# A change to a kernel

A Trainium2 kernel in raw Bass. Each change is traced through the code before it is run; then its result is given, and at the end why.

## The inputs

From the reference program:

~~~python
D_MODEL = 1024
BATCH = 1
SEQ = 1024
DEPTH = 1
DEC_BATCH = 8
DEC_SEQ = 4
PAST_LEN = 2048
PAGE_SIZE = 128
MLA_HEADS = 8
QK_NOPE_DIM = 64
QK_ROPE_DIM = 32
QK_HEAD_DIM = QK_NOPE_DIM + QK_ROPE_DIM
V_HEAD_DIM = 64
Q_LORA = 384
KV_LORA = 256
MLA_WIDTH = MLA_HEADS * V_HEAD_DIM
ROPE_THETA = 10000.0
SM_SCALE = QK_HEAD_DIM ** -0.5
Q_BLOCK = 128
POOL_WINDOWS = (2, 4, 8, 16)
POOL_GROUPS = len(POOL_WINDOWS)
POOL_WIDTH = D_MODEL // 2
POOL_GROUP_DIM = POOL_WIDTH // POOL_GROUPS
POOL_STATE = max(POOL_WINDOWS) - 1
MIX_WIDTH = MLA_WIDTH + POOL_WIDTH
IN_WIDTH = Q_LORA + KV_LORA + QK_ROPE_DIM + POOL_WIDTH
PEER_HEADS = 8
N_KEYS = 128
N_EXPERTS = N_KEYS * N_KEYS
PEER_TOPK = 16
PEER_KEY_DIM = 256
PEER_HALF = PEER_KEY_DIM // 2
PEER_BLOCK = 128
EPS = 1e-6
kernel_name = "hybrid_mla_pool_peer_step"
_drawn_inputs = setup_inputs
def setup_inputs(seed: int = 0) -> dict:
    key = jax.random.key(seed)
    ks = jax.random.split(key, 32)
    f32 = jnp.float32
    n_pages = PAST_LEN // PAGE_SIZE
    used = DEC_BATCH * n_pages
    n_phys = used + max(used // 4, 1)
    def nrm(k, shape, scale):
        return jax.random.normal(k, shape, f32) * scale
    def gain(k, n):
        return 1.0 + 0.05 * jax.random.normal(k, (n,), f32)
    page_table = jax.random.permutation(ks[5], n_phys)[:used].reshape(DEC_BATCH, n_pages).astype(jnp.int32)
    return {
        'x_prompt': nrm(ks[0], (BATCH, SEQ, D_MODEL), 1.0),
        'x_sample': nrm(ks[1], (DEC_BATCH, DEC_SEQ, D_MODEL), 1.0),
        'cache_kv_latent': nrm(ks[2], (n_phys, PAGE_SIZE, KV_LORA), 1.0),
        'cache_k_rope': nrm(ks[3], (n_phys, PAGE_SIZE, QK_ROPE_DIM), 1.0),
        'state_pool': nrm(ks[4], (DEC_BATCH, POOL_STATE, POOL_WIDTH), 1.0),
        'page_table': page_table,
        'g_attn': gain(ks[6], D_MODEL),
        'w_in': nrm(ks[7], (D_MODEL, IN_WIDTH), D_MODEL ** -0.5),
        'g_q_lat': gain(ks[8], Q_LORA),
        'w_q_up': nrm(ks[9], (Q_LORA, MLA_HEADS * QK_HEAD_DIM), Q_LORA ** -0.5),
        'g_kv_lat': gain(ks[10], KV_LORA),
        'g_q_nope': gain(ks[11], QK_NOPE_DIM),
        'g_q_rope': gain(ks[12], QK_ROPE_DIM // 2),
        'g_k_nope': gain(ks[13], QK_NOPE_DIM),
        'g_k_rope': gain(ks[14], QK_ROPE_DIM // 2),
        'w_uk': nrm(ks[15], (KV_LORA, MLA_HEADS, QK_NOPE_DIM), KV_LORA ** -0.5),
        'w_uv': nrm(ks[16], (KV_LORA, MLA_HEADS, V_HEAD_DIM), KV_LORA ** -0.5),
        'w_pool': nrm(ks[17], (POOL_GROUPS, POOL_GROUP_DIM, POOL_GROUP_DIM), POOL_GROUP_DIM ** -0.5),
        'pool_scale': gain(ks[18], POOL_WIDTH),
        'w_o': nrm(ks[19], (MIX_WIDTH, D_MODEL), MIX_WIDTH ** -0.5),
        'g_ffn': gain(ks[20], D_MODEL),
        'w_pq': nrm(ks[21], (D_MODEL, PEER_HEADS * PEER_KEY_DIM), D_MODEL ** -0.5),
        'peer_keys': nrm(ks[22], (PEER_HEADS, 2, N_KEYS, PEER_HALF), PEER_HALF ** -0.5),
        'peer_u': nrm(ks[23], (N_EXPERTS, D_MODEL), D_MODEL ** -0.5),
        'peer_v': nrm(ks[24], (N_EXPERTS, D_MODEL), 0.5),
    }
def setup_inputs(seed=0):
    import zlib
    import numpy as np
    out = dict(_drawn_inputs(seed))
    spreads = {}
    factors = {'g_q_lat': 4.287,
     'g_q_nope': 3.82,
     'g_q_rope': 6.869,
     'g_k_nope': 4.545,
     'g_k_rope': 5.041}
    for name, (base, spread) in spreads.items():
        noise = np.random.default_rng([zlib.crc32(name.encode()), seed]).standard_normal(out[name].shape)
        drawn = base * np.exp(spread * noise) if base else spread * noise
        out[name] = __import__('jax').numpy.asarray(drawn.astype(out[name].dtype))
    for name, factor in factors.items():
        out[name] = (out[name] * factor).astype(out[name].dtype)
    return out
~~~

## The kernel

This version passes the check below. Parts that the changes do not touch are left out, as marked.

~~~python
from contextlib import ExitStack
import numpy as np
import concourse.bass as bass
from concourse import mybir
F32 = mybir.dt.float32
F32R = mybir.dt.float32r
U32 = mybir.dt.uint32
I32 = mybir.dt.int32
ALU = mybir.AluOpType
ACT = mybir.ActivationFunctionType
AX = mybir.AxisListType.X
P = 128
D = 1024
KD = D // P
SEQ = 1024
DEC_B, DEC_S = 8, 4
NS = DEC_B * DEC_S
NT = SEQ + NS
TILES = SEQ // P + 1
PT_TILES = SEQ // P
NPAD = TILES * P
PAST = 2048
PAGES = PAST // P
H = 8
NOPE, ROPE, VD = 64, 32, 64
HD = NOPE + ROPE
HALF = ROPE // 2
QL, KVL = 384, 256
QT, CT = QL // P, KVL // P
PW = 512
G4 = 4
WINDOWS = (2, 4, 8, 16)
PSTATE = 15
IN_W = QL + KVL + ROPE + PW
EPS = 1e-6
SM = HD ** -0.5
NK = 128
# ... lines 38 to 44 stand in the diff
NB = 2
TD = DT // NB
GT = 68
GB = DT // GT
PICKS = H * TOPK
RING_G = 5
NEG = -3.0e38
def with_sems(nc, ctx, names, tag=""):
    sems = {n: nc.alloc_semaphore(tag + n) for n in names.split()}
    def release():
        nc.clear_and_free_semaphores(list(sems.values()))
        nc.all_engine_barrier()
    ctx.callback(release)
    return sems
def after(eng, sem, value):
    if isinstance(value, int) and value <= 0:
        return
    eng.wait_ge(sem, value)
class Gather:
    def __init__(self, nc, ctx, a):
        def sb(name, shape, dt=F32):
            return ctx.enter_context(nc.sbuf_tensor(name, shape, dt))
        self.tables = {"u": a["u_rows"], "v": a["v"].rearrange("i j d -> (i j) d")}
        self.got = [sb(f"x_got{k}", [P, D]) for k in range(RING_G)]
        self.y = [sb(f"x_y{g}", [P, D]) for g in range(TA)]
        self.hidden = sb("x_hidden", [P, TG, PICKS])
        self.gate = sb("x_gate", [P, TG, PICKS])
        self.expert = sb("x_expert", [P, TG, PICKS], U32)
        names = " ".join(f"x_got{k}" for k in range(RING_G))
        self.s = with_sems(nc, ctx, names + " x_used x_gelu x_zero x_w")
        self.order = []
        self.fetched = self.stepped = 0
        self.last = {}
        self.ready = 0
        self.planned = 0
    def plan(self, count):
        self.planned = min(self.planned + count, len(self.order))
        return self.planned + RING_G
    def fetch(self, pool, through):
        s = self.s
        for n in range(self.fetched, min(through, len(self.order))):
            phase, g, k = self.order[n]
            after(pool, s["x_used"], n - RING_G + 1)
            pool.indirect_dma_start(
                out=self.got[n % RING_G][:], out_offset=None, in_=self.tables[phase],
                in_offset=bass.IndirectOffsetOnAxis(ap=self.expert[:, g, k:k + 1], axis=0),
            ).then_inc(s[f"x_got{n % RING_G}"], 16)
            self.fetched = n + 1
    def step(self, dve, count=1):
        s = self.s
        for n in range(self.stepped, min(self.stepped + count, len(self.order))):
            phase, g, k = self.order[n]
            row = self.got[n % RING_G]
            dve.wait_ge(s[f"x_got{n % RING_G}"], 16 * (n // RING_G) + 16)
            if phase == "u":
                dve.scalar_tensor_tensor(out=row[:], in0=row[:], scalar=1.0, in1=self.y[g][:], op0=ALU.mult,
                                         op1=ALU.mult, accum_out=self.hidden[:, g, k:k + 1]).then_inc(s["x_used"], 1)
            else:
                if k:
                    dve.wait_ge(s["x_used"], self.last[g] + 1)
                else:
                    self.weights(dve, g)
                dve.scalar_tensor_tensor(out=self.y[g][:], in0=row[:], scalar=self.hidden[:, g, k:k + 1],
                                         in1=self.y[g][:], op0=ALU.mult, op1=ALU.add).then_inc(s["x_used"], 1)
            self.last[g] = n
            self.stepped = n + 1
    def gelu(self, act, g):
        last = max(n for n, (phase, tile, k) in enumerate(self.order) if phase == "u" and tile == g)
        act.wait_ge(self.s["x_used"], last + 1)
        act.activation(self.hidden[:, g, :], self.hidden[:, g, :], ACT.Gelu).then_inc(self.s["x_gelu"], 1)
    def weights(self, dve, g):
        s = self.s
        dve.wait_ge(s["x_gelu"], g + 1)
        dve.wait_ge(s["x_used"], self.last[g] + 1)
        dve.memset(self.y[g][:], 0.0).then_inc(s["x_zero"], 1)
        dve.tensor_tensor(self.hidden[:, g, :], self.hidden[:, g, :], self.gate[:, g, :], ALU.mult).then_inc(s["x_w"], 1)
        self.ready += 1
        dve.wait_ge(s["x_w"], self.ready)
        dve.wait_ge(s["x_zero"], self.ready)
def mixer_front(nc, a, t0, t1, qk_out, vall, kept, gather, steps):
    with ExitStack() as ctx:
# ... lines 126 to 132 left out
        w_uk, w_uv, ident = kept["w_uk"], kept["w_uv"], kept["ident"]
# ... lines 134 to 175 left out
        def _(sp):
# ... lines 177 to 198 left out
            if t0 == 0:
                sp.dma_start(kept["table"][:], a["page_table"].rearrange("b p -> (b p)").unsqueeze(0)
                             ).then_inc(s["f_kept"], 16)
                sp.dma_start(kept["g_k"][:], a["g_k_col"]).then_inc(s["f_kept"], 16)
                sp.dma_start(kept["newmask"][:], a["newmask"]).then_inc(s["f_kept"], 16)
# ... lines 204 to 218 left out
        def _(pe):
# ... lines 220 to 233 left out
            def rest(t, ahead):
# ... lines 235 to 257 left out
                for half, n in ((0, "f_tr0"), (1, "f_tr1")):
                    for i in range(H):
                        b = (5, 6, 7, 3)[2 * half + i // 4]
                        mm = pe.transpose(banks[b][0:HD, (i % 4) * P:(i % 4 + 1) * P], qk[:, half * H + i, :],
# ... lines 262 to 328 left out
        def _(dve):
# ... lines 330 to 339 left out
            def project(t):
# ... lines 341 to 344 left out
                gather.step(dve, steps[0])
# ... lines 346 to 348 left out
            def rest(t, ahead):
                rc = rope_c[:, t:t + 1, :]
                rs = rope_s[:, t:t + 1, :]
                gather.step(dve, steps[1])
# ... lines 353 to 372 left out
                gather.step(dve, steps[2])
                dve.wait_ge(s["f_kv"], t + 1)
                if t0 + t < PT_TILES:
                    dve.tensor_copy(vall[:, t0 + t:t0 + t + 1, :], banks[4][:, :].unsqueeze(1)).then_inc(s["f_vev"], 1)
# ... lines 377 to 401 left out
def prompt_attention(nc, a, t0, t1, qT, kT, vall, gather, steps):
    with ExitStack() as ctx:
# ... lines 404 to 432 left out
        def heads(eng, start, finish, row_end, finish_first=False):
            def step(head, following):
# ... lines 435 to 439 left out
            for n, head in enumerate(every):
                step(head, every[n + 1] if n + 1 < len(every) else None)
# ... lines 442 to 455 left out
        def _(pe):
            pe.wait_ge(s["a_in"], 32)
            def start(i, h, e):
                n, L = number(i, h), (i + 1) * P
                after(pe, s["a_exp"], n - 1)
                for c in range(0, L, 512):
                    w = min(512, L - c)
                    mm = pe.matmul(score[e][:, c:c + w], qT[0:HD, h, (i - t0) * P:(i - t0 + 1) * P], kT[0:HD, h, c:c + w],
                                   start=True, stop=True)
                mm.then_inc(s["a_s"], 1)
            def finish(i, h, e):
# ... lines 467 to 479 left out
                for k in range(i + 1):
                    if k % 4 == 0:
                        pe.wait_ge(s["a_pt"], batch_number(i, h, k // 4) + 1)
                    mm = pe.matmul(out[e], probT[e][:, k, :], vall[:, k, h * VD:(h + 1) * VD], start=k == 0,
# ... lines 484 to 515 left out
        def _(dve):
# ... lines 517 to 527 left out
            def finish(i, h, e):
                n = number(i, h)
                gather.step(dve, steps.get(i, 0))
# ... lines 531 to 538 left out
def sample_attention(nc, a, qk_s, kept, gather, steps, gelus):
    SQ = DEC_S * H
    with ExitStack() as ctx:
        def sb(name, shape, dt=F32):
            return ctx.enter_context(nc.sbuf_tensor(name, shape, dt))
        ident, w_uk, w_uv, g_k, newmask, table = (
            kept[n] for n in ("ident", "w_uk", "w_uv", "g_k", "newmask", "table"))
# ... lines 546 to 550 left out
        page = [sb(f"d_page{e}", [P, PAGES, KVL + ROPE]) for e in range(2)]
        latent_rows = [sb(f"d_latent{e}", [P, PAGES, KVL]) for e in range(2)]
        krT = [sb(f"d_krT{e}", [ROPE, PAGES, P]) for e in range(2)]
# ... lines 554 to 556 left out
        krsq = sb("d_krsq", [P, PAGES, ROPE])
        krss = sb("d_krss", [P, PAGES])
        kss2 = [sb(f"d_kss{e}", [P, PAGES, H]) for e in range(2)]
        s_all2 = [sb(f"d_s{e}", [P, PAGES + 1, SQ]) for e in range(2)]
# ... lines 561 to 566 left out
        pT = sb("d_pT", [P, PAGES + 1, SQ])
# ... lines 568 to 588 left out
        def sequences(eng, begin, pages, tail, unrolled=False):
# ... lines 590 to 592 left out
            def pair(m):
# ... lines 594 to 596 left out
            if unrolled:
                for m in range(DEC_B // 2 - 1):
                    pair(m)
            else:
                with eng.Fori(0, DEC_B // 2 - 1) as m:
                    pair(m)
            one(DEC_B - 1, 1, DEC_B // 2, tail(DEC_B - 2, 0, DEC_B // 2))
            for step in tail(DEC_B - 1, 1, DEC_B // 2).values():
                step()
        @block.sync
        def _(sp):
            def each_page(b):
                for p in range(PAGES):
                    yield p, sp.value_load(table[0:1, bass.ds(b * PAGES + p, 1)], min_val=0, max_val=n_phys - 1)
# ... lines 611 to 640 left out
        def _(pe):
# ... lines 642 to 649 left out
            def pages(b, e, n, tail):
                cols = bass.ds(b * DEC_S, DEC_S)
                for p in range(PAGES):
                    if p == 0:
                        pe.wait_ge(first_in[e], 32 * FIRST * n)
                    elif p == FIRST:
                        pe.wait_ge(rest_in[e], 32 * (PAGES - FIRST) * n)
                    after(pe, s["d_sq"], b * PAGES + p - 1)
                    after(pe, s["d_sev"], b * PAGES + p - 1)
# ... lines 659 to 667 left out
                    if p == 0:
                        pe.wait_ge(s["d_knew"], b + 1)
                        after(pe, s["d_smask"], b)
                        for h in range(H):
                            mm = pe.matmul(new[0:DEC_S, h * DEC_S:(h + 1) * DEC_S], k_new[:, h, :],
                                           qk_s[0:HD, h, bass.ds(b * DEC_S, DEC_S)], start=True, stop=True)
# ... lines 674 to 676 left out
            def tail(t, e, n):
# ... lines 678 to 689 left out
                def turn_rest():
# ... lines 691 to 693 left out
                    pe.transpose(new[0:SQ, 2 * SQ:2 * SQ + DEC_S], s_all[0:DEC_S, PAGES, :],
                                 ident[0:DEC_S, 0:DEC_S]).then_inc(s["d_tr"], 1)
                def probs():
                    pe.wait_ge(s["d_exp"], t + 1)
                    for p in range(PAGES):
# ... lines 699 to 703 left out
                def latent():
                    pe.wait_ge(latent_in[e], 16 * (PAGES + 1) * n)
                    pe.wait_ge(s["d_pt"], 2 * t + 2)
                    for p in range(PAGES):
                        pe.matmul(lat[0:SQ, 0:KVL], pT[:, p, :], latent_rows[e][:, p, :], start=p == 0, stop=False)
                    pe.matmul(lat[0:SQ, 0:KVL], pT[0:DEC_S, PAGES, :], c_now[e][:], start=False,
# ... lines 710 to 729 left out
        def _(act):
# ... lines 731 to 737 left out
            def pages(b, e, n, tail):
                for p in range(PAGES):
                    if p == ROTARY:
                        act.wait_ge(first_in[e], 32 * FIRST * n)
                        act.wait_ge(rest_in[e], 32 * (PAGES - FIRST) * n)
# ... lines 743 to 747 left out
                    act.wait_ge(s["d_mm"], b * PAGES + p + 1)
                    after(act, s["d_red"], b * PAGES + p - 1)
# ... lines 750 to 753 left out
            def tail(t, e, n):
# ... lines 755 to 774 left out
                def probs():
                    act.wait_ge(s["d_lat"], t)
                    act.wait_ge(s["d_ptr"], 2 * t + 1)
                    act.activation(pT[:, 0:PAGES, :], misc[0][:, :].rearrange("p (k t) -> p k t", t=SQ),
                                   ACT.Copy).then_inc(s["d_pt"], 1)
                    act.wait_ge(s["d_ptr"], 2 * t + 2)
                    act.activation(pT[0:DEC_S, PAGES, :], misc[1][0:DEC_S, 0:SQ], ACT.Copy).then_inc(s["d_pt"], 1)
# ... lines 782 to 795 left out
        def _(dve):
            dve.memset(eps[:], EPS).then_inc(s["d_eps"], 1)
            dve.tensor_scalar(qg[:], qk_s[0:NOPE, 0:H, 0:NS], g_k[0:NOPE, :], None, ALU.mult).then_inc(s["d_qg"], 1)
            dve.tensor_scalar(qr[:], qk_s[NOPE:HD, 0:H, 0:NS], g_k[NOPE:HD, :], None,
                              ALU.mult).then_inc(s["d_qg"], 1)
            def begin(b):
                after(dve, s["d_new"], b)
                dve.tensor_copy(k_new[:], qk_s[0:HD, H:2 * H, bass.ds(b * DEC_S, DEC_S)]).then_inc(s["d_knew"], 1)
                after(dve, s["d_tr"], 5 * (b - 1))
            def pages(b, e, n, tail):
                kss, s_all = kss2[e], s_all2[e]
                for p in range(PAGES):
# ... lines 808 to 813 left out
                    dve.wait_ge(s["d_mm"], b * PAGES + p + 1)
                    dve.tensor_copy(s_all[:, p, :], st[p % 2][:, 0:SQ]).then_inc(s["d_sev"], 1)
                    gather.step(dve, steps[p])
                    dve.wait_ge(s["d_sq"], b * PAGES + p + 1)
                    dve.tensor_reduce(kss[:, p, :], sq[p % 2][:].rearrange("p (h n) -> p h n", n=NOPE), AX,
                                      ALU.add).then_inc(s["d_red"], 1)
                dve.wait_ge(s["d_red"], (b + 1) * PAGES)
                dve.wait_ge(s["d_krss"], b + 1)
                dve.tensor_tensor(kss[:], kss[:], krss[:].unsqueeze(2).to_broadcast((P, PAGES, H)),
                                  ALU.add).then_inc(s["d_ks1"], 1)
                dve.wait_ge(s["d_new"], b + 1)
                dve.tensor_tensor(s_all[0:DEC_S, PAGES, :].rearrange("p (h t) -> p h t", t=DEC_S),
# ... lines 826 to 830 left out
                dve.wait_ge(s["d_sev"], (b + 1) * PAGES)
                sv = s_all[:, 0:PAGES, :].rearrange("p k (h t) -> p (k h) t", t=DEC_S)
                dve.tensor_tensor(sv, sv, kss[:].rearrange("p k h -> p (k h)").unsqueeze(2)
                                  .to_broadcast((P, PAGES * H, DEC_S)), ALU.mult).then_inc(s["d_s1"], 1)
# ... lines 835 to 852 left out
def mixer_out(nc, a, t0, t1, part, gather, steps, gelus):
    with ExitStack() as ctx:
# ... lines 855 to 883 left out
        def tiles(eng, pool, rest):
            def kind(t):
                return (0, None) if t == 0 else (3, 4) if t == PT_TILES else (1, 2)
# ... lines 887 to 891 left out
        def valid(t):
            return NS if t0 + t == PT_TILES else P
        def load_rows(eng, t):
            at = t0 + t
            eng.dma_start(rows_now[:], a["pin_d"][at * P:at * P + P, :]).then_inc(s["o_rows_in"], 16)
            older = a["pin_d"][at * P - P:at * P, :] if 0 < at < PT_TILES else a["state"]
# ... lines 898 to 1004 left out
        def _(dve):
# ... lines 1006 to 1012 left out
            def rest(t, ahead):
                gather.step(dve, steps[0])
# ... lines 1015 to 1024 left out
                gather.step(dve, steps[1])
# ... lines 1026 to 1034 left out
def router(nc, a, t0, t1, queries_of, picks, gather, g0, g1):
    with ExitStack() as ctx:
        tag = f"t{t0}"
        T = t1 - t0
        WIDE = T * P
# ... lines 1040 to 1050 left out
        qT = [sb(f"r_qT{e}", [P, WIDE]) for e in range(2)]
# ... lines 1052 to 1102 left out
        def _(pe):
# ... lines 1104 to 1116 left out
            def score(j, e):
                pe.wait_ge(s["r_qev"], QB * j + QB)
                after(pe, s["r_sev"], BANKS * j)
                for t in range(T):
                    mm = pe.matmul(s_b[t // 4][:, (t % 4) * NK:(t % 4 + 1) * NK], qT[e][:, t * P:(t + 1) * P],
# ... lines 1122 to 1143 left out
        def _(act):
# ... lines 1145 to 1148 left out
            def query(j, e, b):
# ... lines 1150 to 1152 left out
                act.activation(qT[e][:, at:at + n], q_b[(QB * e + b) % 2][:, 0:n],
                               ACT.Copy).then_inc(s["r_qev"], 1)
            def score(m, e, half):
                act.wait_ge(s["r_s"], 2 * m + half + 1)
                after(act, s["c_fi2"], m - 1)
                for c in range(BANKS):
                    n = min(4, T - 4 * c)
                    act.activation(scores[e][:, 4 * c:4 * c + n, half, :],
# ... lines 1161 to 1187 left out
        def _(pool):
# ... lines 1189 to 1199 left out
            def tail(m, e):
                def pick():
                    for k in range(2):
# ... lines 1203 to 1206 left out
                        for step, n in enumerate((8, 4, 2, 1)):
                            pool.wait_ge(s["c_pk"], PICK * (2 * m + k) + step + 1)
# ... lines 1209 to 1214 left out
        def _(dve):
            dve.memset(pad[:], 0.0).then_inc(s["c_pad"], 1)
            if FULL < WIDE:
                for e in range(2):
                    dve.memset(qT[e][:, FULL:WIDE], 0.0).then_inc(s["r_zero"], 1)
# ... lines 1220 to 1368 left out
def experts(nc, a, h2_dense, y, gather, late):
# ... lines 1370 to 1374 left out
    with ExitStack() as ctx:
# ... lines 1376 to 1523 left out
        def _(dve):
# ... lines 1525 to 1534 left out
            def weigh(j, slot, free, row_step):
                g, half = j // 4 % 2, j % 4
                dve.wait_ge(g_in[g], 16 * (j // 8) + 16)
                after(dve, s["e_y"], free)
                for b in range(NB):
                    dve.wait_ge(s["e_gelu"], NB * j + b + 1)
                    w3 = lambda x: x.rearrange("p (b t) -> p b t", t=GT)
                    dve.tensor_tensor(w3(wf[b][:]), w3(wf[b][:]), gate[g][:, GBB * b:GBB * (b + 1), half, :],
                                      ALU.mult).then_inc(s["e_wf"], 1)
                    row_step(b)
                    dve.wait_ge(s["e_wh"], NB * j + b + 1)
                    cols = slice(b * TD, (b + 1) * TD)
                    dve.tensor_tensor(wl[slot][:, cols], wf[b][:], wh[slot][:, cols].bitcast(F32),
                                      ALU.subtract).then_inc(s["e_wl"], 1)
            def add(m, first, row_step):
                n = 0
                for k in range(KD):
                    for b in range(NB):
                        dve.wait_ge(s["e_y"], YB * m + n + 1)
                        after(dve, s["e_yadd"], YB * m)
                        cols = slice(b * TD, (b + 1) * TD)
                        if first:
                            dve.tensor_copy(y[:, k, cols], y_b[n % YBANKS][:, 0:TD]).then_inc(s["e_yadd"], 1)
                        else:
                            dve.tensor_tensor(y[:, k, cols], y_b[n % YBANKS][:, 0:TD], y[:, k, cols],
                                              ALU.add).then_inc(s["e_yadd"], 1)
                        row_step(n)
                        n += 1
            def row_steps(slot):
                gather.step(dve, steps_through(slot + 1) - steps_through(slot))
            def body(i, last):
                for c in range(1, 9):
                    if not last or c < 7:
                        split_u(8 * i + c + 1, (c + 1) % 2)
                    h, q = divmod(c - 1, 4)
                    if q in (0, 2):
                        split_v(2 * i + h, q // 2)
                    at = SLOTS * (2 * i + h) + NB * q
                    if not last or c < 8:
                        weigh(8 * i + c, SLOT[c], YB * (2 * i + (c + 3) // 4 - 1), lambda b: row_steps(at + b))
                    else:
                        for b in range(NB):
                            row_steps(at + b)
                    if q == 3:
                        add(2 * i + h, i == 0 and h == 0, lambda n: row_steps(SLOTS * (2 * i + h) + 4 * NB + n))
            split_u(0, 0)
            split_u(1, 1)
            weigh(0, 0, 0, lambda b: None)
            for i in range(BODIES):
                body(i, i == BODIES - 1)
def finish(nc, a, y, gather):
    with ExitStack() as ctx:
        ident = ctx.enter_context(nc.sbuf_tensor("z_ident", [P, P], F32))
        x1 = ctx.enter_context(nc.sbuf_tensor("z_x1", [P, TILES, D], F32))
        bank = [ctx.enter_context(nc.psum_tensor(f"z_b{e}", [P, D], F32)) for e in range(2)]
        s = with_sems(nc, ctx, "z_id z_in0 z_in1 z_in2 z_tr z_add z_st")
        x_in = [s["z_in0"], s["z_in1"], s["z_in2"]]
        rows = [P] * PT_TILES + [NS]
        block = ctx.enter_context(nc.Block())
        @block.sync
        def _(sp):
            sp.dma_start(ident[:], a["ident"]).then_inc(s["z_id"], 16)
            for t, n in enumerate(rows):
                sp.dma_start(x1[0:n, t, :], a["x1_d"][t * P:t * P + n, :]).then_inc(x_in[t // 3], 16)
            for t, n in enumerate(rows):
                sp.wait_ge(s["z_add"], 2 * t + 2)
                sp.dma_start(a["y_all"][t * P:t * P + n, :], x1[0:n, t, :]).then_inc(s["z_st"], 16)
            sp.wait_ge(s["z_st"], 16 * TILES)
        @block.tensor
        def _(pe):
            pe.wait_ge(s["z_id"], 16)
            for t in range(TG, TILES):
                n = rows[t]
                if t >= TG + 2:
                    pe.wait_ge(s["z_add"], 2 * (t - 1))
                for k in range(KD):
                    mm = pe.transpose(bank[t % 2][0:n, k * P:(k + 1) * P],
                                      y[:, k, t * P - GTOK:t * P - GTOK + n], ident[:])
                mm.then_inc(s["z_tr"], 1)
        @block.vector
        def _(dve):
            for t, n in enumerate(rows):
                if t >= TG:
                    dve.wait_ge(s["z_tr"], t - TG + 1)
                dve.wait_ge(x_in[t // 3], 16 * 3)
                for c in range(2):
                    cols = slice(c * 512, (c + 1) * 512)
                    more = gather.y[t][0:n, cols] if t < TG else bank[t % 2][0:n, cols]
                    dve.tensor_tensor(x1[0:n, t, cols], more, x1[0:n, t, cols], ALU.add).then_inc(s["z_add"], 1)
# ... lines 1624 to 1632 stand in the diff
    n = min(len(rest), len(u))
    return both + rest[n:] + u[n:] + [("v", g, k) for k in range(PICKS) for g in range(TA, TG)]
def build_step(nc, a):
    a["pin_d"] = nc.dram_tensor("pin_d", [NPAD, PW], F32).ap()
    a["mixT_d"] = nc.dram_tensor("mixT_d", [P, G4, NPAD], F32).ap()
    a["x1_d"] = nc.dram_tensor("x1_d", [NPAD, D], F32).ap()
    a["h2_d"] = nc.dram_tensor("h2_d", [NPAD, D], F32).ap()
    a["gates_d"] = nc.dram_tensor("gates_d", [P, GB, NK, GT], F32).ap()
    with ExitStack() as whole:
        def sb(ctx, name, shape, dt=F32):
            return ctx.enter_context(nc.sbuf_tensor(name, shape, dt))
        gather = Gather(nc, whole, a)
        gather.order = early_order()
        with ExitStack() as attention:
            kept = {"ident": sb(attention, "ident_kept", [P, P]), "w_uk": sb(attention, "w_uk_kept", [P, CT, H * NOPE]),
                    "w_uv": sb(attention, "w_uv_kept", [P, CT, H * VD]),
                    "g_k": sb(attention, "g_k_kept", [HD, 1]),
                    "newmask": sb(attention, "newmask_kept", [DEC_S, H, DEC_S]),
                    "table": sb(attention, "table_kept", [1, DEC_B * PAGES], I32)}
            qk_s = sb(attention, "qk_s", [P, 2 * H, P])
            with ExitStack() as prompt:
                kT = sb(prompt, "kT", [P, H, SEQ])
                vall = sb(prompt, "vall", [P, PT_TILES, H * VD])
                def columns(qT, first):
                    def out(which, t):
                        if t == PT_TILES:
                            return qk_s[:, which * H:(which + 1) * H, :]
                        if which:
                            return kT[:, :, t * P:(t + 1) * P]
                        return qT[:, :, (t - first) * P:(t - first + 1) * P]
                    return out
                with nc.sbuf_tensor("qT_early", [P, H, TA * P], F32) as qT:
                    mixer_front(nc, a, 0, TA, columns(qT, 0), vall, kept, gather, (0, 0, 0))
                    prompt_attention(nc, a, 0, TA, qT, kT, vall, gather, {})
                with nc.sbuf_tensor("h2h_early", [P, KD, TA * P], F32R) as h2h, \
                        nc.sbuf_tensor("h2l_early", [P, KD, TA * P], F32R) as h2l:
                    mixer_out(nc, a, 0, TA, lambda k, t: (h2h, h2l)[k][:, :, t * P:(t + 1) * P], gather, (0, 0), ())
# ... lines 1670 to 1677 stand in the diff
            with nc.sbuf_tensor("h2h_rows", [P, KD, GTOK - TA * P], F32R) as h2h, \
                    nc.sbuf_tensor("h2l_rows", [P, KD, GTOK - TA * P], F32R) as h2l:
                def part(k, t):
                    if t < TG:
                        return (h2h, h2l)[k][:, :, (t - TA) * P:(t - TA + 1) * P]
                    return dense[k][:, :, (t - TG) * P:min((t - TG + 1) * P, DT)]
                mixer_out(nc, a, TA, TILES, part, gather, (6, 8), (1,))
                with nc.sbuf_tensor("picks", [P, 3, NPAD - GTOK], F32) as picks:
                    late = GTOK - TA * P
                    blocks = [(0, late, (h2h, h2l), 0)] + [(late + b * TD, TD, dense, b * TD) for b in range(NB)]
                    router(nc, a, TA, TILES, blocks, picks, gather, TA, TG)
                    gate_matrix(nc, a, picks)
# ... lines 1690 to 1696 stand in the diff
    pos = np.zeros(NPAD, f)
    pos[:SEQ] = np.arange(SEQ)
    pos[SEQ:NT] = PAST + np.tile(np.arange(DEC_S), DEC_B)
    inv = (np.float32(10000.0) ** (-np.arange(HALF, dtype=f) / f(HALF))).astype(f)
    ang = (pos[:, None] * inv[None, :]).astype(f)
    cos, sin = np.cos(ang), np.sin(ang)
    tiles = lambda m: np.ascontiguousarray(m.reshape(TILES, P, ROPE).transpose(1, 0, 2).astype(f))
    out = {
        "ident": np.eye(P, dtype=f),
        "rope_c": tiles(np.concatenate([cos, cos], 1)),
        "rope_s": tiles(np.concatenate([-sin, sin], 1)),
        "causal": np.where(np.arange(P)[None, :] <= np.arange(P)[:, None], f(0), f(NEG)),
        "iota": np.tile(np.arange(P, dtype=f), (P, 1)),
    }
    band = np.zeros((P, 5, G4, P), f)
    t = np.arange(P)
    for g, w in enumerate(WINDOWS):
        for kind, at, count in ((0, 0, np.minimum(w, t + 1)), (1, 0, np.full(P, w)), (2, -P, np.full(P, w))):
            src = t[:, None] + at
            inside = (src <= t[None, :]) & (src > t[None, :] - w)
            band[:, kind, g, :] = np.where(inside, f(1) / count[None, :].astype(f), f(0)) - (src == t[None, :])
        for b in range(DEC_B):
            for o in range(DEC_S):
                for r in range(DEC_S):
                    band[b * DEC_S + r, 3, g, b * DEC_S + o] = (r <= o and r > o - w) / f(w) - (r == o)
                for r in range(PSTATE):
                    band[b * PSTATE + r, 4, g, b * DEC_S + o] = (r - PSTATE > o - w) / f(w)
    out["band"] = band
    ok = np.arange(DEC_S)[:, None] <= np.arange(DEC_S)[None, :]
    out["newmask"] = np.ascontiguousarray(np.broadcast_to(np.where(ok, f(0), f(NEG))[:, None, :], (DEC_S, H, DEC_S)))
    return out
def layouts(i):
    f = np.float32
    c = np.ascontiguousarray
    x = np.zeros((NPAD, D), f)
    x[:SEQ], x[SEQ:NT] = i["x_prompt"][0], i["x_sample"].reshape(NS, D)
    rows = lambda w, k: c(w.reshape(k, P, -1).transpose(1, 0, 2))
    lat, kr = i["cache_kv_latent"], i["cache_k_rope"]
    n_phys = lat.shape[0]
    page = np.zeros((n_phys, P, KVL + ROPE), f)
    page[:, :, 0:KVL] = lat.transpose(0, 2, 1).reshape(n_phys, CT, P, P).transpose(0, 2, 1, 3).reshape(n_phys, P, KVL)
    page[:, :, KVL:] = kr
    state = np.zeros((P, PW), f)
    state[:DEC_B * PSTATE] = i["state_pool"].reshape(DEC_B * PSTATE, PW)
    u = i["peer_u"].reshape(NK, NK, KD, P)
    v = i["peer_v"].reshape(NK, NK, D)
    return {
        "x": x,
        "xT": c(x.T.reshape(KD, P, NPAD).transpose(1, 0, 2)),
        "w_in": rows(i["w_in"], KD), "w_q_up": rows(i["w_q_up"], QT),
        "w_uk": rows(i["w_uk"].reshape(KVL, -1), CT), "w_uv": rows(i["w_uv"].reshape(KVL, -1), CT),
        "w_ukT": c(i["w_uk"].transpose(2, 1, 0)),
        "g_attn": c(i["g_attn"].reshape(KD, P).T), "g_q_lat": c(i["g_q_lat"].reshape(QT, P).T),
        "g_kv_lat": i["g_kv_lat"][None], "g_q_nope": i["g_q_nope"][None], "g_q_rope": i["g_q_rope"][None],
        "g_k_nope": i["g_k_nope"][None], "g_k_rope": i["g_k_rope"][None],
        "g_k_col": c(np.concatenate([i["g_k_nope"], i["g_k_rope"], i["g_k_rope"]])[:, None]),
        "page": page, "page_rows": lat, "page_krT": c(kr.transpose(0, 2, 1)),
        "page_table": i["page_table"].astype(np.int32, copy=False),
        "state": state, "state_pool": i["state_pool"],
        "w_pool": c(i["w_pool"].transpose(1, 0, 2)), "pool_scale": c(i["pool_scale"].reshape(G4, P).T),
        "w_o": rows(i["w_o"], KD), "g_ffn": c(i["g_ffn"].reshape(KD, P).T), "g_ffn_row": i["g_ffn"][None],
        "w_pq": c(i["w_pq"].reshape(KD, P, HP, P).transpose(2, 1, 0, 3)),
        "keysT": c(i["peer_keys"].reshape(HP, NK, P).transpose(2, 0, 1)),
        "uT": c(u.transpose(1, 3, 2, 0)),
        "v": v, "u_rows": i["peer_u"],
    }
OUTS = {
    "y_all": [NT, D], "kv_all": [NPAD, KVL], "kr_all": [NPAD, ROPE],
    "pool_prompt": [PSTATE, PW], "pool_sample": [DEC_B, PSTATE, PW],
}
def kernel(**inputs):
    import concourse.bacc as bacc
    from concourse.bass_utils import run_bass_kernel_spmd
    arrays = {**layouts({k: np.asarray(v) for k, v in inputs.items()}), **shape_constants()}
    nc = bacc.Bacc("TRN2", target_bir_lowering=False, num_devices=1)
    a = {n: nc.dram_tensor(n, list(v.shape), mybir.dt.from_np(v.dtype), kind="ExternalInput").ap()
         for n, v in arrays.items()}
    for n, shape in OUTS.items():
        a[n] = nc.dram_tensor(n, shape, F32, kind="ExternalOutput").ap()
    build_step(nc, a)
# ... lines 1777 to 1781 left out
~~~

## The check

Each version is built for the chip and then run in the instruction-level simulator with its race detector on. The run must end, and the outputs must be finite and agree with the reference within bounds. A version can fail by a data race, a semaphore race, a deadlock, NaN or inf, wrong values, a read of memory that it has not written, or a refusal by the build. The simulator fills memory that was never written with NaN and refuses most reads of bytes that still belong to an earlier tile.

## Change 1, to the kernel above

~~~diff
--- before.py
+++ after.py
@@ -38,7 +38,7 @@
 HP = 16
 TOPK = 16
 TB = NT // 3
-TA = 3
+TA = 2
 TG = 4
 GTOK = TG * P
 DT = NT - GTOK
@@ -1624,9 +1624,7 @@
 def early_order():
     u = [[("u", g, k) for k in range(PICKS)] for g in range(TA)]
     v = [[("v", g, k) for k in range(PICKS)] for g in range(TA)]
-    half = PICKS // 2
-    return (u[0] + u[1] + [step for pair in zip(u[2], v[0]) for step in pair] + v[1][:half]
-            + [step for pair in zip(v[1][half:], v[2]) for step in pair] + v[2][half:])
+    return u[0] + u[1] + v[0] + v[1]
 def late_order(rest):
     u = [("u", g, k) for k in range(PICKS) for g in range(TA, TG)]
     both = [step for pair in zip(rest, u) for step in pair]
@@ -1670,8 +1668,8 @@
                     router(nc, a, 0, TA, [(0, TA * P, (h2h, h2l), 0)], None, gather, 0, TA)
                 with nc.sbuf_tensor("qT_late", [P, H, (PT_TILES - TA) * P], F32) as qT:
                     mixer_front(nc, a, TA, TILES, columns(qT, TA), vall, kept, gather, (4, 2, 8))
-                    prompt_attention(nc, a, TA, PT_TILES, qT, kT, vall, gather, {3: 1, 4: 2, 5: 3, 6: 4, 7: 4})
-            sample_attention(nc, a, qk_s, kept, gather, [2] * PAGES, (0,))
+                    prompt_attention(nc, a, TA, PT_TILES, qT, kT, vall, gather, {2: 1, 3: 1, 4: 2, 5: 3, 6: 4, 7: 4})
+            sample_attention(nc, a, qk_s, kept, gather, [1, 1, 1, 2] * (PAGES // 4), (0,))
         with ExitStack() as peer:
             gather.y += [sb(peer, f"x_y{g}", [P, D]) for g in range(TA, TG)]
             dense = (sb(peer, "h2h", [P, KD, DT], F32R), sb(peer, "h2l", [P, KD, DT], F32R))
@@ -1690,7 +1688,7 @@
             begun = gather.planned + RING_G
             gather.order = gather.order[:begun] + late_order(gather.order[begun:])
             y = sb(peer, "y", [P, KD, DT])
-            experts(nc, a, dense, y, gather, (2, *range(TA, TG)))
+            experts(nc, a, dense, y, gather, range(TA, TG))
             finish(nc, a, y, gather)
 def shape_constants():
     f = np.float32
~~~

### Trace

1. Hunks in order.
   - `TA = 3` becomes `TA = 2`. This moves the early/late split, `gather.y`, the qT widths, `h2h_rows`/`h2l_rows` and T in `router`.
   - `early_order` becomes u0, u1, v0, v1, which is 512 entries instead of 768.
   - The prompt attention steps gain `2: 1`.
   - The sample steps go from `[2] * PAGES` to `[1, 1, 1, 2] * (PAGES // 4)`.
   - `experts` receives `range(TA, TG)` instead of `(2, *range(TA, TG))`.

2. Does every row still get all its steps? PICKS is 128. `late_order` makes u and v over g = 2, 3, so u has 256 entries and v has 256. With 512 early entries the total is 1024. The old order gives 768 + 128 + 128, also 1024.

3. Steps consumed before the peer part. `mixer_front` late runs 7 tiles × 14 = 98. Prompt attention runs 8 heads × (1+1+2+3+4+4) = 120, reaching 218. Each sample sequence takes 20, so eight take 160, reaching 378. `mixer_out` runs 7 × 14 = 98, reaching 476. `begun` is 476 + 5 = 481, below 512, so `min(..., len(self.order))` does not clip. Entries 0..480 keep their place when the order is rebuilt, and only those can have been fetched. The plan counts are in left-out lines.

4. The rebuilt tail: rest has 31 entries and n = 31. `both` has 62 entries (481..542), `u[31:]` has 225 (543..767), and v starts at 768. The last u of g=2 is 766 and of g=3 is 767.

5. Does the ring still hold? Fetch n waits `x_used` at n-4, so fetch 5 waits for 1, fetch 300 for 296 and fetch 1023 for 1019. Step n waits for `16 * (n // RING_G) + 16` on its own slot. Neither depends on the order, and one slot semaphore has one DMA in flight, as the Trainium skill's DMA page asks.

6. Are y and hidden ordered for back-to-back v steps? v0's k=0 is n=256. `weights` waits `x_gelu` ≥ 1 and `x_used` ≥ 128, then does the memset and multiply, then waits x_zero and x_w at 1. At k=1, `self.last[g] + 1` is 257, which is the completion of n=256. Each later pick does the same, so the read-after-write in y[0] has its semaphore. In the late part g=2 and g=3 alternate and each waits for its own previous step.

7. Can the gelu of g=0 be late? n=256 falls 38 steps into the sample part, in sequence b=1; previously v0's first entry n=257 came at 196 + 61, also b=1. `gelu` needs `x_used` ≥ 128, passed in the prompt part. The demand stays in the same sequence.

8. The gelu of g=1: v1 starts at n=384. `mixer_out` begins at 378, its first `gather.step(dve, steps[0])` covers 378..383, and tile 0's `steps[1]` starts with 384 and waits for `x_gelu` ≥ 2. Before, v1 began at n=512 with the phase starting at 452, so the wait stood in tile 4 of 6. ACT's call is in left-out lines. Its own wait is `x_used` ≥ 256, met on entry, so a call ahead of the tiles serves tile 0. A call inside a later tile could hang; no printed line shows one.

9. The gelus of g=2 and g=3 in `experts`. The values are (2, 3) in both versions, and a range iterates like the tuple. The count reaches 4, which `weights(3)` demands. Previously gelu(2) had a last u at 511 and v2 began near 613, while u3 ended at 795 and v3 began at 896. Now ACT must issue gelu(2) after DVE can reach 767 and before DVE needs anything later, since v2 begins at 768. A placement computed from `gather.order` follows this; fixed slots could hang. The placement is in left-out lines, so it remains a risk.

10. Space. At the late prompt, qT grows 20 to 24 KiB while one y of 4 KiB leaves: net zero. In `mixer_out` late, the two rows tensors grow by 4 KiB each. Router WIDE goes 768 to 896, adding 512 bytes to each qT. The full total cannot be formed from printed lines. The named ones (ring 20, y 16, lists 6, dense 34, rows 16, picks 7.5 KiB) come near 100 of about 208 KiB.

11. Shapes in `part`: t = 2, 3 give columns 0..255 of a 256-wide tensor. Router blocks are (0, 256), (256, 272), (528, 272), ending at 800, and `dve.memset(qT[e][:, FULL:WIDE], 0.0)` fills 800..895. Score banks: T=7 uses `t // 4` of 0 and 1, as T=6 did; T=2 uses one, as T=3 did. The first query block of 256 columns fits one 512-column bank.

12. Finish: `gather.y[t]` for t < 4. Two tiles exist early and two are appended, so all four exist. y[0] and y[1] stay allocated in `whole`.

13. Weighing: counts, ring, shapes and y order close. The riskiest access is `weights(1)` in tile 0 of `mixer_out`, whose input wait `act.wait_ge(self.s["x_used"], last + 1)` is met on entry; next is the tight gelu window in `experts`. Both hang only if ACT's gelu call is misplaced, too late or too early for its window, which nothing printed shows. The forecast is a pass, with a hang as the alternative.

Verdict before the run: it passes the check (chance of passing: 70 in 100).

### Result

The version passed the check. It also gave the right result on a Trainium2 chip.

## Why change 1 passed

A near version deadlocked:

~~~text
DeadlockException: Deadlock detected!
simulate(): machine quiescent with 21 timeline(s) still parked — deadlock:
  Core 0: DVE waits for ACT, ACT waits for PE, PE waits for DVE.
  The program has branches, so an instruction said to be still to come may never run.
  Core 0: DVE is stuck at I-6105 (EventSemaphore, just before kernel.py:119): x_gelu (Sem106) is 0 and must be >= 1. ACT I-10673 (Activation, kernel.py:114) would add 1, but comes 133 instructions after I-5535, where ACT is stuck; 3 more instructions would add to it.
[cut]
~~~

From that version to this one:

~~~diff
--- before.py
+++ after.py
@@ -1625,5 +1625,5 @@
     u = [[("u", g, k) for k in range(PICKS)] for g in range(TA)]
     v = [[("v", g, k) for k in range(PICKS)] for g in range(TA)]
-    return u[0] + [step for pair in zip(u[1], v[0]) for step in pair] + v[1]
+    return u[0] + u[1] + v[0] + v[1]
 def late_order(rest):
     u = [("u", g, k) for k in range(PICKS) for g in range(TA, TG)]
~~~

The most breakable place is where the first v step of a tile meets its gelu. `weights` runs `dve.wait_ge(s["x_gelu"], g + 1)` in DVE's program. `prompt_attention` takes no gelus argument, while `sample_attention` is called with `(0,)`. DVE takes 98 steps in the late `mixer_front` and 120 in prompt attention, so entries 0..217 are consumed before the sample part.

`return u[0] + u[1] + v[0] + v[1]` puts the first v0 at 256, 38 steps into the sample part. v1 starts at 384, after `mixer_out`, called with `(1,)`, has begun at 378.

The near version's `zip(u[1], v[0])` puts the first v0 at 129, inside prompt attention. Its message matches: DVE waits for `x_gelu` >= 1, and ACT I-10673, which would add it, comes 133 instructions after I-5535, where ACT is stuck. ACT waits for PE and PE for DVE. The exact ACT, PE wait pair is cut; likely it is attention's own handshake.

The deciding rule comes from the code and the message: an in-program wait must not precede work that the other engine needs before it can issue the increment.

The trace in hindsight. The forecast was right. Steps 7 and 8 decided it, by placing v0 and v1 against the phases that take gelus 0 and 1.

Step 9 has two false counts of the earlier order. "last u at 511" should be 510, since u2 starts at 256 and takes every second entry. "u3 ended at 795" should be 796, from 541 + 2 × 127 + 1.

The ACT placements in steps 8 and 9 and the space total in step 10 rested on left-out lines. The pass settles that neither gelu placement hangs and that the kernel fits. The trace did not name early interleaving of v0 as the hazard that the new order avoids.

To carry over. When a change reorders work consumed by count across phases, convert each entry that waits on another engine into its phase, and check that the other engine issues its increment in that phase or earlier, without first needing work that the waiting engine has behind that wait.
